# A change to a kernel

A Trainium2 kernel in raw Bass. Each change is traced through the code before it is run; then its result is given, and at the end why.

## The inputs

From the reference program:

~~~python
D_MODEL = 1024
BATCH = 1
SEQ = 256
DEPTH = 1
ATT_HEADS = 8
HEAD_DIM = 64
ATT_WIDTH = ATT_HEADS * HEAD_DIM
MOBA_BLOCK = 256
MOBA_TOPK = 3
MOBA_QCHUNK = 32
REL_BUCKETS = 32
REL_MAX_DIST = 128
SSM_WIDTH = D_MODEL // 2
SSM_GROUP = 16
SSM_GROUPS = SSM_WIDTH // SSM_GROUP
SSM_STATE = 64
DT_MIN = 1e-3
DT_MAX = 1e-1
N_BRANCH = 2
IN_WIDTH = 3 * ATT_WIDTH + SSM_WIDTH + N_BRANCH * D_MODEL
N_EXPERTS = 32
TOP_K = 4
D_FF = D_MODEL
SWIGLU_ALPHA = 1.702
SWIGLU_LIMIT = 7.0
MOE_BLOCK = 256
RMS_EPS = 1e-6
N_MOD = 6
kernel_name = "hybrid_s5_moba_moe_adaln_block"
_drawn_inputs = setup_inputs
def setup_inputs(seed: int = 0) -> dict:
    key = jax.random.key(seed)
    ks = iter(jax.random.split(key, 32))
    f32 = jnp.float32
    L, D, G, P, C = DEPTH, D_MODEL, SSM_GROUPS, SSM_STATE, SSM_GROUP
    def nrm(shape, scale):
        return jax.random.normal(next(ks), shape, f32) * scale
    return {
        "x": nrm((BATCH, SEQ, D), 1.0),
        "c": nrm((BATCH, D), 1.0),
        "rel_bias": nrm((REL_BUCKETS, ATT_HEADS), 0.5),
        "w_ada": nrm((L, D, N_MOD * D), 0.5 * D ** -0.5),
        "b_ada": nrm((L, N_MOD * D), 0.02),
        "g_pre_mix": 1.0 + nrm((L, D), 0.05),
        "g_post_mix": 1.0 + nrm((L, D), 0.05),
        "g_pre_ffn": 1.0 + nrm((L, D), 0.05),
        "g_post_ffn": 1.0 + nrm((L, D), 0.05),
        "w_in": nrm((L, D, IN_WIDTH), D ** -0.5),
        "ssm_a_re": -0.5 + nrm((L, G, P), 0.01),
        "ssm_a_im": math.pi * jnp.arange(P, dtype=f32)[None, None, :] + nrm((L, G, P), 0.01),
        "ssm_log_dt": jax.random.uniform(next(ks), (L, G), f32,
                                         minval=math.log(DT_MIN), maxval=math.log(DT_MAX)),
        "ssm_b_re": nrm((L, G, P, C), (2 * C) ** -0.5),
        "ssm_b_im": nrm((L, G, P, C), (2 * C) ** -0.5),
        "ssm_c_re": nrm((L, G, C, P), (2 * P) ** -0.5 * 4.0),
        "ssm_c_im": nrm((L, G, C, P), (2 * P) ** -0.5 * 4.0),
        "ssm_d": nrm((L, SSM_WIDTH), 1.0),
        "w_glu": nrm((L, SSM_WIDTH, 2 * SSM_WIDTH), SSM_WIDTH ** -0.5),
        "w_ssm_out": nrm((L, SSM_WIDTH, D), SSM_WIDTH ** -0.5),
        "w_att_out": nrm((L, ATT_WIDTH, D), ATT_WIDTH ** -0.5),
        "w_out": nrm((L, D, D), D ** -0.5),
        "w_router": nrm((L, D, N_EXPERTS), D ** -0.5),
        "b_router": nrm((L, N_EXPERTS), 0.01),
        "w_exp_in": nrm((L, N_EXPERTS, D, 2 * D_FF), D ** -0.5),
        "b_exp_in": nrm((L, N_EXPERTS, 2 * D_FF), 0.01),
        "w_exp_out": nrm((L, N_EXPERTS, D_FF, D), D_FF ** -0.5),
        "b_exp_out": nrm((L, N_EXPERTS, D), 0.01),
    }
def setup_inputs(seed=0):
    import zlib
    import numpy as np
    out = dict(_drawn_inputs(seed))
    spreads = {}
    factors = {'g_post_ffn': 4.236,
     'ssm_a_re': 6.972,
     'b_router': 4.014,
     'b_exp_in': 8.0,
     'b_exp_out': 8.0}
    for name, (base, spread) in spreads.items():
        noise = np.random.default_rng([zlib.crc32(name.encode()), seed]).standard_normal(out[name].shape)
        drawn = base * np.exp(spread * noise) if base else spread * noise
        out[name] = __import__('jax').numpy.asarray(drawn.astype(out[name].dtype))
    for name, factor in factors.items():
        out[name] = (out[name] * factor).astype(out[name].dtype)
    return out
~~~

## The kernel

This version passes the check below. Parts that the changes do not touch are left out, as marked.

~~~python
from contextlib import ExitStack
import math
import numpy as np
import concourse.bass as bass
from concourse import mybir
F32 = mybir.dt.float32
F32R = mybir.dt.float32r
I32 = mybir.dt.int32
U32 = mybir.dt.uint32
ALU = mybir.AluOpType
ACT = mybir.ActivationFunctionType
AX = mybir.AxisListType.X
P = 128
D = 1024
T = 256
TT = T // P
KD = D // P
HEADS, HD = 8, 64
AW = HEADS * HD
SW = D // 2
KS = SW // P
GROUPS, GC, GP = 32, 16, 64
ST = GROUPS * GP // P
BUCKETS, MAX_DIST = 32, 128
NE, TOPK, FF = 32, 4, 1024
CAP = {"B": P, "H": P // 2, "Q": P // 4}
UNIT = P // 2
LIMIT, ALPHA = 7.0, 1.702
EPS = 1e-6
MASKED = -1.0e30
NOWHERE = 1000.0
GELU_C = math.sqrt(2.0 / math.pi)
ROUND = 12582912.0
C_ID, C_ONE, C_TRI, C_IOTA = 0, P, 2 * P, 3 * P
C_EVEN = 4 * P
C_ODD = C_EVEN + 1
C_KEY = C_ODD + 1
C_KEYC = C_KEY + NE
C_E = C_KEYC + 1
C_RANK = C_E + 1
C_HALF = C_RANK + NE
C_DIAG = C_HALF + P
C_HOT = C_DIAG + NE
N_HOT = 2 * T - 1
C_QUART = C_HOT + N_HOT
C_N = C_QUART + 2 * P
MIX = ["sc1a", "sc1b", "sh1a", "sh1b", "u", "gt1a", "q", "gt1b", "k", "sh2a", "v", "sh2b", "ga0", "ga1",
       "sc2a", "gs0", "sc2b", "gs1", "gt2a", "glu", "gt2b", "ao", "so", "wo0", "wo1"]
ADA = ["sc1a", "sc1b", "sh1a", "sh1b", "gt1a", "gt1b", "sh2a", "sh2b", "sc2a", "sc2b", "gt2a", "gt2b"]
ADA_BANK = [4, 5, 4, 5, 3, 3, 3, 3, 0, 1, 0, 1]
SPLIT_ADA = 4
ADA_HEAD = {1: 8, 2: 9, 4: 10, 5: 11}
ADA_ROW = {n: 2 * ["sh1", "sc1", "gt1", "sh2", "sc2", "gt2"].index(n[:3]) + (n[3] == "b") for n in ADA}
MIX_SLOTS = 4
PW = 4096
GATHERS = ["B", "QQHH", "HHH", "QBQ", "HHH", "QBQ", "HHH", "QBQ", "HHH", "QBQ", "HQQ"]
KIND = "".join(GATHERS)
FIRST_OF = [sum(map(len, GATHERS[:g])) for g in range(len(GATHERS) + 1)]
GROUP_OF = [g for g, kinds in enumerate(GATHERS) for _ in kinds]
assert len(KIND) == NE and KIND[0] == "B"
WIDTH = [sum(CAP[k] for k in kinds) for kinds in GATHERS]
COLUMN = [sum(CAP[KIND[q]] for q in range(FIRST_OF[GROUP_OF[p]], FIRST_OF[GROUP_OF[p] + 1])
              if "BHQ".index(KIND[q]) < "BHQ".index(KIND[p]) or (KIND[q] == KIND[p] and q < p)) for p in range(NE)]
XE_W = max(WIDTH)
BY_SIZE = [p for kind in "BHQ" for p in range(NE) if KIND[p] == kind]
N_BIG, N_HALF = KIND.count("B"), KIND.count("H")
SLOTS = 15
SLOT_W = 2048
SLOT_AT = [8, 9, 10, 11, 2, 3, 4, 5, 6, 7, 0, 1, 12, 13, 14]
def parts(g):
    n = 512 // WIDTH[g]
    return [(g, k, n) for k in range(0, KD, n)]
ROUNDS = parts(0)
FIRST_ROUNDS = len(ROUNDS)
ROUNDS_AT = {p: [] for p in range(NE)}
for g in range(len(GATHERS) - 1):
    n = -(-len(parts(g + 1)) // len(GATHERS[g]))
    for t in range(len(GATHERS[g])):
        ROUNDS_AT[FIRST_OF[g] + t] = parts(g + 1)[n * t:n * t + n]
        ROUNDS += ROUNDS_AT[FIRST_OF[g] + t]
THROUGH = [sum(r[0] <= g for r in ROUNDS) for g in range(len(GATHERS))]
CHUNK = [sum(2 if q == "B" else 1 for q in KIND[:p]) for p in range(NE + 1)]
LOADS = [(0, "in", k) for k in range(8)] + [(0, "out", k) for k in range(4)] + [(1, "in", k) for k in range(8)]
for p in range(2, NE):
    LOADS += [(p, "in", k) for k in range(8)] + [(p - 1, "out", k) for k in range(4)]
LOADS += [(NE - 1, "out", k) for k in range(4)]
LOAD = {what: n for n, what in enumerate(LOADS)}
PASSES = -(-(T - CAP["Q"]) // UNIT)
FILLS = []
for name in MIX:
    if name in ("glu", "ao"):
        FILLS += [(name, b, "act") for b in range(4)]
    elif name == "so":
        FILLS += [(name, b, "dve") for b in range(4)]
    elif name not in ADA and name[:2] != "wo":
        FILLS += [(name, b, "act") for b in range(2)]
FILLS += [(f"wo{n}", a, "act") for a in range(TT) for n in range(2)]
FILL = {(name, b): f for f, (name, b, _) in enumerate(FILLS)}
def used_up(n):
    return 1 + max(f for f, (name, _, _) in enumerate(FILLS) if name == MIX[n])
def emptied(f):
    who = FILLS[f][2]
    return who, sum(x[2] == who for x in FILLS[:f + 1])
def constants():
    c = np.zeros((P, C_N), np.float32)
# ... lines 106 to 133 left out
class Steps:
    def __init__(self, eng, sem):
        self.eng, self.sem, self.n, self.at = eng, sem, 0, 0
    def do(self, ins):
        ins.then_inc(self.sem, 1)
        self.n += 1
    def settle(self):
        self.eng.wait_ge(self.sem, self.at + self.n)
def build(nc, x, c, rel_bias, w_ada, b_ada, g_pre_mix, g_post_mix, g_pre_ffn, g_post_ffn, w_in,
          ssm_a_re, ssm_a_im, ssm_log_dt, ssm_b_re, ssm_b_im, ssm_c_re, ssm_c_im, ssm_d, w_glu,
          w_ssm_out, w_att_out, w_out, w_router, b_router, w_exp_in, b_exp_in, w_exp_out, b_exp_out,
          const, bias_line, bias_rows, out):
    ctx = ExitStack()
    with ctx:
        def sb(name, shape, dt=F32):
            return ctx.enter_context(nc.sbuf_tensor(name, shape, dt))
        def sem(name):
            return ctx.enter_context(nc.semaphore(name))
        cst = sb("cst", [P, C_HOT])
        xs = sb("xs", [P, TT, D])
        hT = sb("hT", [P, KD, T])
        row_a = sb("row_a", [P, D])
        row_b = sb("row_b", [P, D])
        row_g = sb("row_g", [P, D])
        small = sb("small", [P, 832])
        flag = sb("flag", [P, 8], I32)
        idx = sb("idx", [P, TT, 8], U32)
        order = sb("order", [1, PASSES * NE], I32)
        with ExitStack() as mixer:
            ring = mixer.enter_context(nc.sbuf_tensor("ring", [P, MIX_SLOTS + 2, PW], F32))
            work = mixer.enter_context(nc.sbuf_tensor("work", [P, 19712], F32))
        ring_w = sb("ring_w", [P, SLOTS, SLOT_W])
        xe = sb("xe", [P, 2, KD, XE_W])
        aT = sb("aT", [P, 4, 4, P])
        pickT = sb("pickT", [P, 2, T])
        sel = sb("sel", [P, 2, 2 * P], F32R)
        sb("gap", [P, 512])
        route = sb("route", [P, 2048])
        sb("gap2", [P, 256])
        sb("row_g2_place", [P, D])
        b1_b2 = sb("b1_b2", [P, 2 * D])
        b1_raw, b2_place = b1_b2[:, 0:D], b1_b2[:, D:2 * D]
        y_out = b1_b2[:, :].rearrange("p (c n) -> p c n", c=4)
        b1_hl = sb("b1_hl", [P, D], F32R)
        quart = sb("quart", [P, 2 * P])
        psum = ctx.enter_context(nc.psum_tensor("psum", [P, 8, 512], F32))
        bank = [psum[:, i, :] for i in range(8)]
        bu_re, bu_im = psum[:, 0:2, 0:T], psum[:, 0:2, T:2 * T]
        at = [0]
        def carve(n):
            at[0] += n
            assert at[0] <= 19712
            return work[:, at[0] - n:at[0]]
        ident = cst[:, C_ID:C_ID + P]
        ones = cst[:, C_ONE:C_ONE + P]
# ... lines 189 to 215 left out
        BT = btct[:, 0:1024].rearrange("p (r j s) -> p r j s", r=2, j=4)
        CT = btct[:, 1024:2048].rearrange("p (r j s) -> p r j s", r=2, j=4)
# ... lines 218 to 245 left out
        def routing(n):
            ro[0] += n
            assert ro[0] <= 2048
            return route[:, ro[0] - n:ro[0]]
# ... lines 250 to 254 left out
        pick = routing(2 * TT * XE_W).rearrange("p (b a s) -> p b a s", b=2, a=TT)
# ... lines 256 to 263 left out
        h2 = hT[:, :, :].rearrange("p k t -> p (k t)").rearrange("p (a n) -> p a n", a=TT)
        y_fin = h2
        sm = [0]
        def little(n):
            sm[0] += n
            assert sm[0] <= 832
            return small[:, sm[0] - n:sm[0]]
# ... lines 271 to 293 left out
        w_in_sem = [sem(f"w_in{s}") for s in range(SLOTS)]
# ... lines 295 to 304 left out
        moe_in = sem("moe_in")
# ... lines 306 to 315 left out
        bu_done, bu_read, x_ready, y_done = sem("bu_done"), sem("bu_read"), sem("x_ready"), sem("y_done")
        y_read = sem("y_read")
        s_done, logits_ready, exp_done, probs_ready, p_turned, pT_ready = (
            sem("s_done"), sem("logits_ready"), sem("exp_done"), sem("probs_ready"), sem("p_turned"), sem("pT_ready"))
# ... lines 320 to 335 left out
        acc_ready = sem("acc_ready")
        x_pick, x_gathered, x_in_place, x_up, x_g, x_u, x_th, x_act, x_turned, x_aT, x_y, x_copied, x_done = (
            sem(f"x_{n}") for n in ("pick", "gathered", "in_place", "up", "g", "u", "th", "act", "turned", "aT", "y",
                                    "copied", "done"))
        out_ready, stored = sem("out_ready"), sem("stored")
        def broadcast(vec, n0, n1):
            return vec[0:1, n0:n1].broadcast_to([P, n1 - n0])
        def moe_source(e, which, k):
            if which == "in":
                return w_exp_in[0][e, k * P:(k + 1) * P, :].rearrange("o p n -> (o p) n")
            return w_exp_out[0][e, 2 * k * P:2 * (k + 1) * P, :].rearrange("o (p j) n -> (o p) (j n)", j=2)
        def slot_w(s):
            return ring_w[:, SLOT_AT[s], :]
        def freed(n):
            p, which, k = LOADS[n]
            if (which, k) == ("out", 3):
                return y_ready, p + 1
            s = n % SLOTS
            return w_free[s], sum(m % SLOTS == s and LOADS[m][1:] != ("out", 3) for m in range(n + 1))
        def is_big(p):
            return KIND[p] == "B"
        def act_width(p):
            return 256 if KIND[p] == "Q" else 512
        def acc(a, n):
            return bank[4 + n][:, a * 256:(a + 1) * 256]
        def by_tile(v):
            return v.rearrange("p (m t) -> p m t", m=2)
        def unit(eng, steps):
            steps.do(eng.tensor_tensor(n1, e_re, e_re, ALU.mult))
            steps.do(eng.tensor_tensor(n2, e_im, e_im, ALU.mult))
            steps.settle()
            steps.do(eng.tensor_tensor(n1, n1, n2, ALU.add))
            steps.settle()
            steps.do(eng.tensor_scalar(n1, n1, -0.5, 1.5, ALU.mult, ALU.add))
            steps.settle()
            steps.do(eng.tensor_tensor(e_re, e_re, n1, ALU.mult))
            steps.do(eng.tensor_tensor(e_im, e_im, n1, ALU.mult))
            steps.settle()
        def double(eng, steps, n, tiles):
            def over_t(v):
                v = v[:, tiles]
                return v.rearrange("p (s o) -> p s o", o=1).broadcast_to([P, tiles.stop - tiles.start, n])
# ... lines 378 to 388 left out
        def level(eng, steps, n):
            unit(eng, steps)
            double(eng, steps, n, slice(0, ST))
            steps.do(eng.tensor_tensor(n1, e_re, e_re, ALU.mult))
            steps.do(eng.tensor_tensor(n2, e_im, e_im, ALU.mult))
            steps.settle()
            steps.do(eng.tensor_tensor(e_im, e_re, e_im, ALU.mult))
            steps.settle()
            steps.do(eng.tensor_scalar(e_im, e_im, 2.0, None, ALU.mult))
            steps.do(eng.tensor_tensor(e_re, n1, n2, ALU.subtract))
            steps.settle()
        def slot(s, k):
            return ring[:, s, :].rearrange("p (k n) -> p k n", k=k)
        block = ctx.enter_context(nc.Block())
        @block.sync
        def _(sp):
# ... lines 405 to 427 left out
            for n, name in enumerate(MIX):
# ... lines 429 to 436 left out
                if n >= MIX_SLOTS:
                    before = MIX[n - MIX_SLOTS]
                    if before in ADA:
                        m = ADA.index(before)
                        sp.wait_ge(ada_done if m < SPLIT_ADA else ada_summed, m + 1)
                    else:
                        sp.wait_ge(fill_done, used_up(n - MIX_SLOTS))
                src, k = source(name)
                sp.dma_start(slot(s, k), src.rearrange("(k p) n -> p k n", p=P)).then_inc(slot_in[s], 16)
            def load(n, e):
                _, which, k = LOADS[n]
                if n >= SLOTS:
                    sp.wait_ge(*freed(n - SLOTS))
                sp.dma_start(slot_w(n % SLOTS), moe_source(e, which, k)).then_inc(w_in_sem[n % SLOTS], 16)
            sp.wait_ge(x_ready, 8)
            first = slice(0, 1)
            for n in range(4):
                load(n, first)
            for name, s in (("ao", 1), ("so", 2), ("wo0", 3), ("wo1", 0)):
                assert MIX.index(name) % MIX_SLOTS == s
                sp.wait_ge(fill_done, used_up(MIX.index(name)))
                n = SLOT_AT.index(2 * s)
                load(n, first)
                load(n + 1, first)
            sp.wait_ge(order_ready, 1)
            sp.wait_ge(x1_ready, TT)
            expert_at = {}
            for n in range(12, len(LOADS)):
                p = LOADS[n][0]
                if p and p not in expert_at:
                    expert_at[p] = bass.ds(sp.value_load(order[0:1, p:p + 1], min_val=0, max_val=NE - 1), 1)
                load(n, expert_at[p])
            sp.wait_ge(route_ready, 1)
            more = sp.value_load(flag[0:1, 0:1], min_val=0, max_val=1)
            with sp.If(more > 0):
                with sp.Fori(0, PASSES * NE) as f:
                    sp.wait_ge(x_done, f + 1)
                    e = bass.ds(sp.value_load(order[0:1, bass.ds(f, 1)], min_val=0, max_val=NE - 1), 1)
                    for s in range(12):
                        which, k = ("in", s) if s < 8 else ("out", s - 8)
                        sp.dma_start(slot_w(s), moe_source(e, which, k)).then_inc(w_in_sem[s], 16)
            for a in range(TT):
                sp.wait_ge(out_ready, a + 1)
                sp.dma_start(out[0, a * P:(a + 1) * P, :], xs[:, a, :]).then_inc(stored, 16)
            sp.wait_ge(stored, 16 * TT)
        @block.gpsimd
        def _(pool):
            G = Steps(pool, g_step)
            gtt = pool.tensor_tensor
            def gchain(ins):
                G.do(ins)
                G.settle()
# ... lines 489 to 492 left out
            def root(n, bias):
                gchain(pool.tensor_scalar(ms[:, n:n + 1], ss[:, n:n + 1], 1.0 / D, bias, ALU.mult, ALU.add))
                gtt(rstd[:, n:n + 1], ms[:, n:n + 1], nhalf[:, 0:1], ALU.pow).then_inc(rstd_ready, 1)
# ... lines 496 to 509 left out
            def bias_matrix(h):
                if h >= 2:
                    pool.wait_ge(logits_ready, h - 1)
                else:
                    pool.wait_ge(vcol_ready, 1)
                for a, (lo, hi) in enumerate(((0, P), (P, 3 * P))):
                    src = bass.AP(tensor=bias_rows.tensor, offset=h * P * 512 + T - 1 - a * P,
                                  ap=[[511, P], [1, hi - lo]])
                    pool.dma_start(bias_m[h % 2][:, lo:hi], src).then_inc(bias_in[h % 2], 16)
# ... lines 519 to 547 left out
            for h in range(3, HEADS):
                bias_matrix(h)
            pool.wait_ge(ada_done, len(ADA))
            pool.dma_start(b2all, b_exp_out[0]).then_inc(moe_in, 16)
            pool.dma_start(quart[:, :], const[:, C_QUART:C_N]).then_inc(moe_in, 16)
# ... lines 553 to 573 left out
        def _(pe):
            def arrive(name):
                n = MIX.index(name)
                pe.wait_ge(slot_in[n % MIX_SLOTS], 16 * (n // MIX_SLOTS + 1))
                return n % MIX_SLOTS
            def free_bank(f):
                if f >= 2:
                    who, count = emptied(f - 2)
                    pe.wait_ge(emptied_sem[who], count)
                return bank[4 + f % 2]
# ... lines 584 to 618 left out
            def tokens(name, a, lhs):
                s = MIX.index(name) % MIX_SLOTS
                f = FILL[(name, a)]
                out_b = free_bank(f)
                w = slot(s, 8)
                for k in range(KD):
                    mm = pe.matmul(out_b[:, :], lhs[:, k, a * P:(a + 1) * P], w[:, k, :],
                                   start=k == 0, stop=k == KD - 1)
                mm.then_inc(fill_done, 1)
# ... lines 628 to 700 left out
            def scores(h):
                if h >= 2:
                    pe.wait_ge(pT_ready, h - 1)
                if h == 0:
                    pe.wait_ge(act_emptied, emptied(FILL[("v", 1)])[1])
                r = 64 * (h % 2)
                o = bank[6 + h % 2]
                for a in range(TT):
                    mm = pe.matmul(o[:, a * P:a * P + (a + 1) * P], qT[r:r + 64, h // 2, a * P:(a + 1) * P],
                                   kT[r:r + 64, h // 2, 0:(a + 1) * P], start=True, stop=True,
                                   tile_position=(r, 0))
                mm.then_inc(s_done, 1)
            scores(0)
            scores(1)
            def values(h):
                pe.wait_ge(pT_ready, h + 1)
                if h % 2 == 0 and h >= 2:
                    pe.wait_ge(att_ready, h // 2)
                if h == 0:
                    pe.wait_ge(ada_emptied, 8)
                r = 64 * (h % 2)
                o = bank[3][r:r + 64, 0:T]
                pe.matmul(o, vv[:, 0, h * HD:(h + 1) * HD], pt_m[h % 2][:, 0:T], start=True, stop=False,
                          tile_position=(0, r))
                pe.matmul(o[:, P:T], vv[:, 1, h * HD:(h + 1) * HD], pt_m[h % 2][:, T:3 * P],
                          start=False, stop=True, tile_position=(0, r)).then_inc(pv_done, 1)
# ... lines 727 to 766 left out
            def turn_h2(a):
                pe.wait_ge(normed, TT + a + 1)
                for n in range(2):
                    if a:
                        pe.wait_ge(rT_ready, n + 1)
                    for k in range(4):
                        mm = pe.transpose(bank[6 + n][:, k * P:(k + 1) * P],
                                          h2[:, a, (4 * n + k) * P:(4 * n + k + 1) * P], ident)
                    mm.then_inc(h_turned, 1)
            def logits(a):
                pe.wait_ge(rT_ready, 2 * a + 2)
                for k in range(KD):
                    pe.matmul(bank[a][:, 0:NE], rT[:, k, a * P:(a + 1) * P], wr[:, k, :], start=k == 0, stop=False)
                pe.matmul(bank[a][:, 0:NE], ones[0:1, :], br[:, :], start=False, stop=True).then_inc(logit_done, 1)
            pe.wait_ge(ada_emptied, len(ADA))
            pe.wait_ge(moe_in, 128)
            turn_h2(0)
            logits(0)
            turn_h2(1)
            logits(1)
            pe.wait_ge(mask_ready, 1)
            pe.matmul(bank[3][:, 0:NE], tri, msk[:, 0, :], start=True, stop=True)
            pe.matmul(bank[3][:, NE:2 * NE], ones, msk[:, 0, :], start=True, stop=False)
            pe.matmul(bank[3][:, NE:2 * NE], tri, msk[:, 1, :], start=False, stop=True)
            pe.matmul(bank[3][:, 2 * NE:3 * NE], ones, msk[:, 0, :], start=True, stop=False)
            pe.matmul(bank[3][:, 2 * NE:3 * NE], ones, msk[:, 1, :], start=False, stop=True).then_inc(rank_done, 1)
            def gather(n, out_b):
                g, k0, k_n = ROUNDS[n]
                pe.wait_ge(pick_ready, g + 1)
                w = WIDTH[g]
                for j in range(k_n):
                    k = k0 + j
                    for a in range(TT):
                        mm = pe.matmul(out_b[:, j * w:(j + 1) * w], h2[:, a, k * P:(k + 1) * P], pick[:, g % 2, a, 0:w],
                                       start=a == 0, stop=a == TT - 1)
                mm.then_inc(gathered, 1)
            pe.wait_ge(rg_ready, 1)
            for a in range(TT):
                mm = pe.transpose(bank[2][0:2 * NE, a * P:(a + 1) * P], rg[:, a, :], ident)
            mm.then_inc(rg_turned, 1)
            for n in range(FIRST_ROUNDS):
                gather(n, bank[4 + n])
            pe.wait_ge(pos_ready, 1)
# ... lines 810 to 822 left out
            def begin_sums():
                for a in range(TT):
                    for n in range(4):
                        pe.matmul(acc(a, n), rgT[NE:2 * NE, a * P:(a + 1) * P], b2all[:, 256 * n:256 * n + 256],
                                  start=a == 0, stop=False, skip_group_check=True)
            left = [None]
            def shared_bank(copied, count):
                if left[0]:
                    pe.wait_ge(*left[0])
                left[0] = (copied, count)
                return bank[3]
            def arrived(p, which, k):
                n = LOAD[(p, which, k)]
                pe.wait_ge(w_in_sem[n % SLOTS], 16 * (n // SLOTS + 1))
                return slot_w(n % SLOTS), w_free[n % SLOTS]
            def up(p, h):
                c = CHUNK[p] + h
                if c:
                    pe.wait_ge(u_ready, c)
                if p > 1:
                    pe.wait_ge(y_copied, p - 1)
                if c == 0:
                    pe.wait_ge(perm_read, 1)
                g = GROUP_OF[p]
                pe.wait_ge(xe_in, THROUGH[g])
                rows = xe[:, g % 2, :, COLUMN[p]:COLUMN[p] + CAP[KIND[p]]]
                for k in range(8):
                    w, free = arrived(p, "in", k)
                    for b in range(2):
                        if is_big(p):
                            mm = pe.matmul(bank[b], rows[:, k, :], w[:, FF * b + 512 * h:FF * b + 512 * h + 512],
                                           start=k == 0, stop=False, skip_group_check=True)
                        elif KIND[p] == "H":
                            for n in range(2):
                                mm = pe.matmul(bank[b][64 * n:64 * n + 64, :], rows[:, k, :],
                                               w[:, FF * b + 512 * n:FF * b + 512 * n + 512], start=k == 0, stop=False,
                                               tile_position=(0, 64 * n), skip_group_check=True)
                        else:
                            for n in range(4):
                                mm = pe.matmul(bank[0][32 * n:32 * n + 32, 256 * b:256 * b + 256], rows[:, k, :],
                                               w[:, FF * b + 256 * n:FF * b + 256 * n + 256], start=k == 0 and b == 0, stop=False,
                                               tile_position=(0, 32 * n), skip_group_check=True)
                    if h == 1 or not is_big(p):
                        mm.then_inc(free, 1)
                pe.wait_ge(sel_ready, p + 1)
                for b in range(2):
                    if KIND[p] == "Q":
                        for i in range(2):
                            mm = pe.matmul(bank[0][:, 256 * b:256 * b + 256], sel[:, p % 2, i * P:(i + 1) * P],
                                           b1_hl[:, 512 * b + 256 * i:512 * b + 256 * i + 256], start=False, stop=i == 1,
                                           skip_group_check=True)
                    else:
                        half = slice(64 * h, 64 * h + 64) if is_big(p) else slice(0, P)
                        mm = pe.matmul(bank[b], sel[half, p % 2, 0:P], b1_hl[half, 512 * b:512 * b + 512],
                                       start=False, stop=True, skip_group_check=True)
                mm.then_inc(up_done, 1)
            def turn_act(p, h):
                c = CHUNK[p] + h
                out_b = shared_bank(aT_ready, c + 1)
                pe.wait_ge(act_ready, c + 1)
                for s in range(act_width(p) // 256):
                    for j in range(2):
                        q = 2 * s + j
                        mm = pe.transpose(out_b[:, q * P:(q + 1) * P], act_t[:, c % 2, 256 * s + j:256 * s + 256:2], ident)
                mm.then_inc(act_turned, 1)
# ... lines 888 to 917 left out
            def turn_pick(p):
                out_b = shared_bank(pickT_ready, p + 1)
                pe.wait_ge(pick_g_ready, p + 1)
                for a in range(TT):
                    mm = pe.transpose(out_b[:, a * P:(a + 1) * P], pick_g[:, a, :], ident)
                mm.then_inc(pick_turned, 1)
            def combine(p):
# ... lines 925 to 927 left out
                for a in range(TT):
                    turned = pickT[:, p % 2, a * P:(a + 1) * P]
                    for n in range(4):
# ... lines 931 to 933 left out
                        elif KIND[p] == "H":
                            m = 2 * (n % 2) + n // 2
                            rows = slice(64 * (n % 2), 64 * (n % 2) + 64)
                            mm = pe.matmul(acc(a, m), turned[rows], y_out[rows, c % 4, 256 * (m % 2):256 * (m % 2) + 256],
                                           start=False, stop=p == NE - 1, tile_position=(rows.start, 0), skip_group_check=True)
                        else:
                            rows = slice(32 * n, 32 * n + 32)
                            mm = pe.matmul(acc(a, n), turned[rows], y_out[rows, c % 4, 0:256],
                                           start=False, stop=p == NE - 1, tile_position=(rows.start, 0), skip_group_check=True)
                if p == NE - 1:
                    mm.then_inc(acc_ready, 1)
            gathers = iter(range(FIRST_ROUNDS, len(ROUNDS)))
            pe.wait_ge(b1_ready, 2)
            for p in range(NE):
                up(p, 0)
                if p == 0:
                    begin_sums()
                if p and is_big(p - 1):
                    turn_act(p - 1, 1)
                for s in range(4):
                    if p:
                        down(p - 1, s)
                    if s < len(ROUNDS_AT[p]):
                        n = next(gathers)
                        gather(n, shared_bank(xe_in, n + 1))
                    if s == max(2, len(ROUNDS_AT[p]) - 1):
                        turn_pick(p)
                turn_act(p, 0)
# ... lines 962 to 966 left out
                down(NE - 1, s)
            combine(NE - 1)
            pe.wait_ge(route_ready, 1)
            more = pe.value_load(flag[0:1, 0:1], min_val=0, max_val=1)
            with pe.If(more > 0):
                with pe.Fori(0, PASSES * NE) as f:
                    pe.wait_ge(x_pick, f + 1)
                    for k in range(8):
                        for a in range(TT):
                            pe.matmul(bank[3][:, k * 64:k * 64 + 64], h2[:, a, k * P:(k + 1) * P], pick[:, 0, a, 0:64],
                                      start=a == 0, stop=a == TT - 1)
                    for a in range(TT):
                        mm = pe.transpose(bank[2][:, a * P:(a + 1) * P], pick_g[:, a, :], ident)
                    mm.then_inc(x_gathered, 1)
                    pe.wait_ge(x_in_place, f + 1)
                    for s in range(8):
                        pe.wait_ge(w_in_sem[s], f * 16 + 16 * (sum(n % SLOTS == s for n in range(len(LOADS))) + 1))
                        for b in range(2):
                            for n in range(2):
                                pe.matmul(bank[b][64 * n:64 * n + 64, :], xe[:, 0, s, 0:64],
                                          slot_w(s)[:, FF * b + 512 * n:FF * b + 512 * n + 512], start=s == 0, stop=False,
                                          tile_position=(0, 64 * n), skip_group_check=True)
                    for b in range(2):
                        mm = pe.matmul(bank[b], sel[:, 0, 0:P], b1_hl[:, 512 * b:512 * b + 512], start=False, stop=True,
                                       skip_group_check=True)
                    mm.then_inc(x_up, 1)
                    pe.wait_ge(x_act, f + 1)
                    for s in range(2):
                        for j in range(2):
                            q = 2 * s + j
                            mm = pe.transpose(bank[3][:, q * P:(q + 1) * P], act_t[:, 0, 256 * s + j:256 * s + 256:2], ident)
                    mm.then_inc(x_turned, 1)
                    pe.wait_ge(x_aT, f + 1)
                    for s in range(4):
                        pe.wait_ge(w_in_sem[8 + s], f * 16 + 16 * (sum(n % SLOTS == 8 + s for n in range(len(LOADS))) + 1))
                        for j in range(2):
                            for n in range(2):
                                mm = pe.matmul(bank[2][64 * n:64 * n + 64, :],
                                               aT[:, 0, 2 * (s % 2) + j, 64 * (s // 2):64 * (s // 2) + 64],
                                               slot_w(8 + s)[:, D * j + 512 * n:D * j + 512 * n + 512],
                                               start=s == 0 and j == 0, stop=s == 3 and j == 1, tile_position=(0, 64 * n),
                                               skip_group_check=True)
                    mm.then_inc(x_y, 1)
                    pe.wait_ge(x_copied, f + 1)
# ... lines 1011 to 1018 left out
        def _(act):
# ... lines 1020 to 1041 left out
            for m, dst in enumerate((BT, CT)):
                act.wait_ge(bc_turned, m + 1)
                for r in range(2):
                    last = act.activation(dst[:, r, :, :].rearrange("p j s -> p (j s)"), bank[2 * m + r], ACT.Copy)
                last.then_inc(bc_ready, 1)
            for g in range(4):
                act.wait_ge(h_turned, g + 1)
                act.activation(hT[:, 2 * g:2 * g + 2, :].rearrange("p k t -> p (k t)"), bank[6 + g % 2][:, :],
                               ACT.Copy).then_inc(hT_ready, 1)
            def empty(name, b, dst, func=ACT.Copy, scale=1.0):
                f = FILL[(name, b)]
                act.wait_ge(fill_done, f + 1)
                act.activation(dst, bank[4 + f % 2][:, :], func, scale=scale).then_inc(act_emptied, 1)
            def two(view, b):
                return view[:, 2 * b:2 * b + 2, :].rearrange("p k t -> p (k t)")
# ... lines 1057 to 1066 left out
            def pair_out(j):
                act.wait_ge(pv_done, 2 * j + 2)
                act.activation(attT[:, j, :], bank[3][:, 0:T], ACT.Copy).then_inc(att_ready, 1)
# ... lines 1070 to 1096 left out
            def square_x1(n):
                act.wait_ge(x1_ready, n + 1)
                act.activation(junk, xs[:, n, :], ACT.Square, accum_out=ss[:, n:n + 1]).then_inc(x1_squares, 1)
                act.wait_ge(x1_squares, n + 1)
# ... lines 1101 to 1112 left out
            def turned(a):
                for n in range(2):
                    act.wait_ge(h_turned, 4 + 2 * a + n + 1)
                    act.activation(rT[:, 4 * n:4 * n + 4, a * P:(a + 1) * P],
                                   bank[6 + n].rearrange("p (k t) -> p k t", k=4), ACT.Copy).then_inc(rT_ready, 1)
# ... lines 1118 to 1131 left out
            def rows_in(n, in_b):
                act.wait_ge(gathered, n + 1)
                g, k0, k_n = ROUNDS[n]
                act.activation(xe[:, g % 2, k0:k0 + k_n, 0:WIDTH[g]],
                               in_b[:, 0:k_n * WIDTH[g]].rearrange("p (k s) -> p k s", k=k_n), ACT.Copy).then_inc(xe_in, 1)
            def gate_tanh(p, h):
                act.wait_ge(g_ready, CHUNK[p] + h + 1)
                w = act_width(p)
                act.activation(th_c[:, 0:w], g_c[:, 0:w], ACT.Tanh, scale=ALPHA / 2).then_inc(gate_th, 1)
            def act_in(p, h):
                c = CHUNK[p] + h
                act.wait_ge(act_turned, c + 1)
                w = act_width(p)
                act.activation(aT[:, c % 4, :, :].rearrange("p q s -> p (q s)")[:, 0:w], bank[3][:, 0:w], ACT.Copy
                               ).then_inc(aT_ready, 1)
            def pick_in(p):
                act.wait_ge(pick_turned, p + 1)
                act.activation(pickT[:, p % 2, :], bank[3][:, 0:T], ACT.Copy).then_inc(pickT_ready, 1)
            def y_in(p):
                act.wait_ge(y_ready, p + 1)
                for n in range(2 if is_big(p) else 1):
                    w = act_width(p)
                    last = act.activation(y_out[:, (CHUNK[p] + n) % 4, 0:w], bank[(2, 0)[n]][:, 0:w], ACT.Copy)
                last.then_inc(y_copied, 1)
            for n in range(FIRST_ROUNDS):
                rows_in(n, bank[4 + n])
# ... lines 1158 to 1190 left out
        def _(dve):
            V = Steps(dve, v_step)
            tt, ts, stt = dve.tensor_tensor, dve.tensor_scalar, dve.scalar_tensor_tensor
            def chain(ins):
                V.do(ins)
                V.settle()
# ... lines 1197 to 1205 left out
            for k in range(KD // 2):
                last = ts(cond_b[:, k, :], ones, cond_c[:, KD // 2 + k:KD // 2 + k + 1], None, ALU.mult)
            last.then_inc(cond_ready, 1)
            V.do(ts(lam, are, -1e-4, None, ALU.min))
            chain(tt(theta, aim, ldt, ALU.mult))
# ... lines 1211 to 1215 left out
            for cc in (6.28125, c2, rest - c2):
                chain(stt(theta, m1, -cc, theta, ALU.mult, ALU.add))
            ts(theta, theta, 3.1415925, -3.1415925, ALU.min, ALU.max).then_inc(theta_ready, 1)
            dve.wait_ge(sine_ready, 3)
            chain(tt(ec, ec, ec, ALU.mult))
# ... lines 1221 to 1241 left out
            def over_c(v):
                return v.rearrange("p (s o) -> p s o", o=1).broadcast_to([P, ST, GC])
            for r, (a, b, op) in enumerate(((0, 1, ALU.subtract), (1, 0, ALU.add))):
                V.do(tt(b_tmp, b_in[:, a, :, :], over_c(zre), ALU.mult))
                chain(tt(b_tmp2, b_in[:, b, :, :], over_c(zim), ALU.mult))
                for g in range(2):
                    rows = slice(64 * g, 64 * g + 64)
                    last = tt(b_bar[rows, r, :, GC * g:GC * g + GC], b_tmp[rows], b_tmp2[rows], op)
                    if r == 0 or g == 0:
                        chain(last)
            last.then_inc(bc_padded, 1)
            for r in range(2):
                for g in range(2):
                    last = ts(c_pad[:, r, :, 64 * g:64 * g + 64], c_in[:, r, :, :], cst[:, C_EVEN + g:C_EVEN + g + 1],
                              1.0 if r == 0 else -1.0, ALU.mult, ALU.mult)
            last.then_inc(bc_padded, 1)
            def sum_ada(n):
                name = ADA[n]
# ... lines 1260 to 1272 left out
            def empty_ada(n):
                name = ADA[n]
                src = bank[ADA_BANK[n]]
                dve.wait_ge(ada_done, n + 1)
                v = slice(512 * (name[3] == "b"), 512 * (name[3] == "b") + 512)
                if name[:2] == "sh":
                    dve.tensor_copy(row_b[:, v], src).then_inc(ada_emptied, 1)
                    return
                row, g_in = {"sc1": (row_a, g_pre_in), "gt1": (row_g, g_mix_in), "sc2": (row_a, g_ffn_in),
                             "gt2": (row_g2, g_post_in)}[name[:3]]
                dve.wait_ge(g_in, 16)
                stt(row[:, v], src, 1.0 if name[:2] == "sc" else 0.0, row[:, v], ALU.add, ALU.mult).then_inc(ada_emptied, 1)
            sum_ada(0)
            sum_ada(1)
# ... lines 1287 to 1291 left out
            for a in range(TT):
                last = stt(xs[:, a, :], xs[:, a, :], rstd[:, a:a + 1], row_a[:, :], ALU.mult, ALU.mult)
            last.then_inc(scaled, 1)
            dve.wait_ge(scaled, 1)
            def shift(half):
                dve.wait_ge(ada_done, 3 + half)
                v = slice(512 * half, 512 * half + 512)
                V.do(tt(xs[:, 0, v], xs[:, 0, v], bank[4 + half], ALU.add))
                tt(xs[:, 1, v], xs[:, 1, v], bank[4 + half], ALU.add).then_inc(normed, 1)
# ... lines 1301 to 1313 left out
            def skip(j):
                dve.wait_ge(y_done, 2 * j + 2)
                stt(uT[:, j, :], uT[:, j, :], dcol[:, j:j + 1], bank[2][:, 0:T],
                    ALU.mult, ALU.add).then_inc(y_read, 1)
            tp3 = by_tile(tp)
            for n in range(8):
# ... lines 1320 to 1337 left out
                for m in range(2):
                    decay = rho[:, 2 * n + m:2 * n + m + 1].broadcast_to([P, T])
                    for z in (zr, zi):
                        v = z[:, m * T:(m + 1) * T]
                        last = dve.tensor_tensor_scan(v, decay, v, 0.0, ALU.mult, ALU.add)
                        if m == 0 or z is zr:
                            V.do(last)
                last.then_inc(z_ready, 1)
                dve.wait_ge(z_ready, n + 1)
                if n % 2 == 0:
# ... lines 1348 to 1351 left out
            def gelu():
                skip(3)
                dve.wait_ge(y_read, 4)
                chain(tt(gt_, yv, yv, ALU.mult))
                chain(ts(gt_, gt_, 0.044715, 1.0, ALU.mult, ALU.add))
                tt(gt_, gt_, yv, ALU.mult).then_inc(gelu_in, 1)
# ... lines 1358 to 1396 left out
            dve.wait_ge(x_again, 16 * TT)
            dve.wait_ge(ada_emptied, len(ADA))
            for a in range(TT):
                dve.wait_ge(rstd_ready, TT + 2 * a + 1)
# ... lines 1401 to 1404 left out
                chain(stt(h2[:, a, :], xs[:, a, :], rstd[:, a:a + 1], row_a[:, :], ALU.mult, ALU.mult))
                tt(h2[:, a, :], h2[:, a, :], row_b[:, :], ALU.add).then_inc(normed, 1)
            def largest(a):
                dve.wait_ge(logit_done, a + 1)
                chain(dve.tensor_copy(lgr[:, a, :], bank[a][:, 0:NE]))
                chain(dve.max(top[:, a, :], lgr[:, a, :]))
                V.do(dve.max_index(idx[:, a, :], top[:, a, :], lgr[:, a, :]))
                ts(ms2[:, a:a + 1], top[:, a, 0:1], -1.0, None, ALU.mult).then_inc(top_ready, 1)
# ... lines 1413 to 1417 left out
            def by_choice(v):
                return v[:, :, 0:TOPK].rearrange("p a (j o) -> p a j o", o=1).broadcast_to([P, TT, TOPK, NE])
# ... lines 1420 to 1439 left out
            def picked():
                V.settle()
                dve.sem_inc(pick_ready, 1)
# ... lines 1443 to 1465 left out
            def spread(v, n):
                return v.rearrange("p (o s) -> p o s", o=1).broadcast_to([P, n, v.shape[1]])
# ... lines 1468 to 1483 left out
            def pick_gates(p):
                if p:
                    dve.wait_ge(pick_turned, p)
                for a in range(TT):
                    row, gate = rowp[:, a, p:p + 1], gatp[:, a, p:p + 1]
                    cap = CAP[KIND[p]]
                    last = ts(pick_g[:, a, :].rearrange("p (o s) -> p o s", s=cap), spread(iota[:, 0:cap], P // cap), row, gate,
                              ALU.is_equal, ALU.mult)
                    if a == 0:
                        V.do(last)
                last.then_inc(pick_g_ready, 1)
            def select(p):
                if p >= 2:
                    dve.wait_ge(up_done, CHUNK[p - 1])
                mask = {"B": ones, "H": cst[:, C_HALF:C_HALF + P], "Q": quart[:, :]}[KIND[p]]
                ts(sel[:, p % 2, 0:mask.shape[1]], mask, pos[:, p:p + 1], None, ALU.mult).then_inc(sel_ready, 1)
            def chunk(p, h):
# ... lines 1501 to 1506 left out
                ts(g, bank[0][:, 0:w], LIMIT, None, ALU.min).then_inc(g_ready, 1)
                ts(u, bank[0][:, 256:512] if KIND[p] == "Q" else bank[1], LIMIT, -LIMIT, ALU.min, ALU.max).then_inc(u_ready, 1)
                dve.wait_ge(g_ready, c + 1)
                dve.wait_ge(u_ready, c + 1)
# ... lines 1511 to 1532 left out
            with dve.If(more > 0):
# ... lines 1534 to 1543 left out
                with dve.Fori(0, PASSES * NE) as f:
# ... lines 1545 to 1552 left out
                    ts(g_c, bank[0], LIMIT, None, ALU.min).then_inc(x_g, 1)
                    ts(u_c, bank[1], LIMIT, -LIMIT, ALU.min, ALU.max).then_inc(x_u, 1)
                    dve.wait_ge(x_u, 2 * f + 1)
                    stt(u_c, u_c, 1.0, g_c, ALU.add, ALU.mult).then_inc(x_u, 1)
# ... lines 1557 to 1570 left out
_INS = ["x", "c", "rel_bias", "w_ada", "b_ada", "g_pre_mix", "g_post_mix", "g_pre_ffn", "g_post_ffn", "w_in",
        "ssm_a_re", "ssm_a_im", "ssm_log_dt", "ssm_b_re", "ssm_b_im", "ssm_c_re", "ssm_c_im", "ssm_d", "w_glu",
        "w_ssm_out", "w_att_out", "w_out", "w_router", "b_router", "w_exp_in", "b_exp_in", "w_exp_out", "b_exp_out"]
def kernel(**inputs):
# ... lines 1575 to 1578 left out
    for name in _INS:
        a = np.ascontiguousarray(inputs[name])
        arrays[f"in_{name}"] = a
        args.append(nc.dram_tensor(f"in_{name}", a.shape, mybir.dt.from_np(a.dtype), kind="ExternalInput").ap())
    arrays["in_const"] = constants()
    args.append(nc.dram_tensor("in_const", (P, C_N), F32, kind="ExternalInput").ap())
    args.append(nc.dram_tensor("bias_line", (HEADS, N_HOT), F32, kind="Internal").ap())
    args.append(nc.dram_tensor("bias_rows", (HEADS, P, 512), F32, kind="Internal").ap())
    args.append(nc.dram_tensor("out_0", (1, T, D), F32, kind="ExternalOutput").ap())
# ... lines 1588 to 1591 left out
~~~

## The check

Each version is built for the chip and then run in the instruction-level simulator with its race detector on. The run must end, and the outputs must be finite and agree with the reference within bounds. A version can fail by a data race, a semaphore race, a deadlock, NaN or inf, wrong values, a read of memory that it has not written, or a refusal by the build. The simulator fills memory that was never written with NaN and refuses most reads of bytes that still belong to an earlier tile.

## Change 1, to the kernel above

~~~diff
--- before.py
+++ after.py
@@ -64,9 +64,9 @@
 XE_W = max(WIDTH)
 BY_SIZE = [p for kind in "BHQ" for p in range(NE) if KIND[p] == kind]
 N_BIG, N_HALF = KIND.count("B"), KIND.count("H")
-SLOTS = 15
+SLOTS = 14
 SLOT_W = 2048
-SLOT_AT = [8, 9, 10, 11, 2, 3, 4, 5, 6, 7, 0, 1, 12, 13, 14]
+SLOT_AT = [8, 9, 10, 11, 2, 3, 4, 5, 6, 7, 0, 1, 12, 13]
 def parts(g):
     n = 512 // WIDTH[g]
     return [(g, k, n) for k in range(0, KD, n)]
@@ -163,6 +163,7 @@
             ring = mixer.enter_context(nc.sbuf_tensor("ring", [P, MIX_SLOTS + 2, PW], F32))
             work = mixer.enter_context(nc.sbuf_tensor("work", [P, 19712], F32))
         ring_w = sb("ring_w", [P, SLOTS, SLOT_W])
+        sb("gap0", [P, SLOT_W])
         xe = sb("xe", [P, 2, KD, XE_W])
         aT = sb("aT", [P, 4, 4, P])
         pickT = sb("pickT", [P, 2, T])
@@ -342,10 +343,13 @@
             return vec[0:1, n0:n1].broadcast_to([P, n1 - n0])
         def moe_source(e, which, k):
             if which == "in":
-                return w_exp_in[0][e, k * P:(k + 1) * P, :].rearrange("o p n -> (o p) n")
+                return w_exp_in[0][e, k * P:(k + 2) * P, :].rearrange("o (p j) n -> (o p) (j n)", j=2)
             return w_exp_out[0][e, 2 * k * P:2 * (k + 1) * P, :].rearrange("o (p j) n -> (o p) (j n)", j=2)
         def slot_w(s):
             return ring_w[:, SLOT_AT[s], :]
+        def arrivals(n):
+            s = n % SLOTS
+            return 16 * sum(m % SLOTS == s and not (LOADS[m][1] == "in" and LOADS[m][2] % 2) for m in range(n + 1))
         def freed(n):
             p, which, k = LOADS[n]
             if (which, k) == ("out", 3):
@@ -445,6 +449,17 @@
                 sp.dma_start(slot(s, k), src.rearrange("(k p) n -> p k n", p=P)).then_inc(slot_in[s], 16)
             def load(n, e):
                 _, which, k = LOADS[n]
+                if which == "in":
+                    if k % 2:
+                        return
+                    if n >= SLOTS:
+                        sp.wait_ge(*freed(n - SLOTS))
+                        sp.wait_ge(*freed(n + 1 - SLOTS))
+                    s = SLOT_AT[n % SLOTS]
+                    assert SLOT_AT[(n + 1) % SLOTS] == s + 1
+                    sp.dma_start(ring_w[:, s:s + 2, :].rearrange("p s n -> p (s n)"), moe_source(e, which, k)
+                                 ).then_inc(w_in_sem[n % SLOTS], 16)
+                    return
                 if n >= SLOTS:
                     sp.wait_ge(*freed(n - SLOTS))
                 sp.dma_start(slot_w(n % SLOTS), moe_source(e, which, k)).then_inc(w_in_sem[n % SLOTS], 16)
@@ -472,9 +487,12 @@
                 with sp.Fori(0, PASSES * NE) as f:
                     sp.wait_ge(x_done, f + 1)
                     e = bass.ds(sp.value_load(order[0:1, bass.ds(f, 1)], min_val=0, max_val=NE - 1), 1)
-                    for s in range(12):
-                        which, k = ("in", s) if s < 8 else ("out", s - 8)
-                        sp.dma_start(slot_w(s), moe_source(e, which, k)).then_inc(w_in_sem[s], 16)
+                    for s in range(0, 8, 2):
+                        at = SLOT_AT[s]
+                        sp.dma_start(ring_w[:, at:at + 2, :].rearrange("p s n -> p (s n)"), moe_source(e, "in", s)
+                                     ).then_inc(w_in_sem[s], 16)
+                    for s in range(8, 12):
+                        sp.dma_start(slot_w(s), moe_source(e, "out", s - 8)).then_inc(w_in_sem[s], 16)
             for a in range(TT):
                 sp.wait_ge(out_ready, a + 1)
                 sp.dma_start(out[0, a * P:(a + 1) * P, :], xs[:, a, :]).then_inc(stored, 16)
@@ -790,6 +808,9 @@
             pe.matmul(bank[3][:, NE:2 * NE], tri, msk[:, 1, :], start=False, stop=True)
             pe.matmul(bank[3][:, 2 * NE:3 * NE], ones, msk[:, 0, :], start=True, stop=False)
             pe.matmul(bank[3][:, 2 * NE:3 * NE], ones, msk[:, 1, :], start=False, stop=True).then_inc(rank_done, 1)
+            def h2_part(a, k):
+                first = 2 * P * (k // 2) + k % 2
+                return h2[:, a, first:2 * P * (k // 2 + 1):2]
             def gather(n, out_b):
                 g, k0, k_n = ROUNDS[n]
                 pe.wait_ge(pick_ready, g + 1)
@@ -797,7 +818,7 @@
                 for j in range(k_n):
                     k = k0 + j
                     for a in range(TT):
-                        mm = pe.matmul(out_b[:, j * w:(j + 1) * w], h2[:, a, k * P:(k + 1) * P], pick[:, g % 2, a, 0:w],
+                        mm = pe.matmul(out_b[:, j * w:(j + 1) * w], h2_part(a, k), pick[:, g % 2, a, 0:w],
                                        start=a == 0, stop=a == TT - 1)
                 mm.then_inc(gathered, 1)
             pe.wait_ge(rg_ready, 1)
@@ -833,7 +854,8 @@
                 return bank[3]
             def arrived(p, which, k):
                 n = LOAD[(p, which, k)]
-                pe.wait_ge(w_in_sem[n % SLOTS], 16 * (n // SLOTS + 1))
+                led = k - k % 2 if which == "in" else k
+                pe.wait_ge(w_in_sem[LOAD[(p, which, led)] % SLOTS], arrivals(LOAD[(p, which, led)]))
                 return slot_w(n % SLOTS), w_free[n % SLOTS]
             def up(p, h):
                 c = CHUNK[p] + h
@@ -973,14 +995,16 @@
                     pe.wait_ge(x_pick, f + 1)
                     for k in range(8):
                         for a in range(TT):
-                            pe.matmul(bank[3][:, k * 64:k * 64 + 64], h2[:, a, k * P:(k + 1) * P], pick[:, 0, a, 0:64],
+                            pe.matmul(bank[3][:, k * 64:k * 64 + 64], h2_part(a, k), pick[:, 0, a, 0:64],
                                       start=a == 0, stop=a == TT - 1)
                     for a in range(TT):
                         mm = pe.transpose(bank[2][:, a * P:(a + 1) * P], pick_g[:, a, :], ident)
                     mm.then_inc(x_gathered, 1)
                     pe.wait_ge(x_in_place, f + 1)
                     for s in range(8):
-                        pe.wait_ge(w_in_sem[s], f * 16 + 16 * (sum(n % SLOTS == s for n in range(len(LOADS))) + 1))
+                        led = s - s % 2
+                        last = max(n for n in range(len(LOADS)) if n % SLOTS == led)
+                        pe.wait_ge(w_in_sem[led], f * 16 + arrivals(last) + 16)
                         for b in range(2):
                             for n in range(2):
                                 pe.matmul(bank[b][64 * n:64 * n + 64, :], xe[:, 0, s, 0:64],
@@ -998,7 +1022,8 @@
                     mm.then_inc(x_turned, 1)
                     pe.wait_ge(x_aT, f + 1)
                     for s in range(4):
-                        pe.wait_ge(w_in_sem[8 + s], f * 16 + 16 * (sum(n % SLOTS == 8 + s for n in range(len(LOADS))) + 1))
+                        last = max(n for n in range(len(LOADS)) if n % SLOTS == 8 + s)
+                        pe.wait_ge(w_in_sem[8 + s], f * 16 + arrivals(last) + 16)
                         for j in range(2):
                             for n in range(2):
                                 mm = pe.matmul(bank[2][64 * n:64 * n + 64, :],
~~~

### Trace

1. The diff, hunk by hunk.
- `SLOTS` goes from 15 to 14 and `SLOT_AT` loses 14: `ring_w` shape, the number of `w_in_sem` and `w_free`, every `n % SLOTS`.
- `gap0` of `[P, 2048]` is added after `ring_w`: SBUF addresses.
- `moe_source` "in" takes 256 rows, two per partition: source `[128, 4096]`.
- `arrivals(n)` is new: the count on `w_in_sem[n % 14]`.
- `load`: an even "in" load fills two slots after two `freed` waits, an odd one returns.
- SP overflow loop: four double loads on `w_in_sem[0, 2, 4, 6]`, four single loads on slots 8 to 11.
- `h2_part(a, k)` is new: a step-2 slice of `h2`.
- `gather` uses it as stationary operand.
- `arrived` waits on the even load of the pair.
- PE overflow loop: `h2_part`, and new wait values for "in" and "out" slots.

2. Space. `ring_w` shrinks by 2048 × 4 = 8192 bytes per partition and `gap0` adds 8192. `xe` and all later tensors keep their addresses over `ring` and `work`. Nothing reads `gap0`.

3. Does an "in" pair ever straddle the ring's end or a break in `SLOT_AT`? `LOADS` is made of groups of 8 and 4 starting at 0, so `n` and `k` have equal parity and `len(LOADS)` = 32 × 12 = 384. With 14 slots an even `n` gives an even slot index. The pairs of `SLOT_AT` are (8,9), (10,11), (2,3), (4,5), (6,7), (0,1), (12,13). Each is adjacent, so `assert SLOT_AT[(n + 1) % SLOTS] == s + 1` holds. For n = 12, `(1, "in", 0)` goes to places 12 and 13. For n = 14 it goes to 8 and 9.

4. Shapes and layout. `w_exp_in[0]` is `[32, 1024, 2048]`. Rows `k*P:(k+2)*P` for k = 6 are 768:1024, in bounds. After `"o (p j) n -> (o p) (j n)"`, partition p holds rows 128k + 2p and 128k + 2p + 1, 16 KiB contiguous. The destination `ring_w[:, s:s + 2, :]` flattened is `[128, 4096]`, so place s holds row 128k + 2p and place s + 1 holds row 128k + 2p + 1. Does the gathered activation match? `h2_part(a, 0)` is `0:256:2`, features 2p. `h2_part(a, 1)` is `1:256:2`, features 2p + 1. `h2_part(a, 6)` is `768:1024:2` and `h2_part(a, 7)` is `769:1024:2`. Each has 128 columns, which become output partitions, so `xe[p, ., k, .]` holds feature 256(k//2) + 2p + k%2. For k = 6 the weight row is 768 + 2p, for k = 7 it is 769 + 2p. `arrived` still returns `slot_w(n % SLOTS)` of the own `n`. The contraction pairs the right rows.

5. Is the strided stationary operand legal? It is fp32 in SBUF, partitions from dim 0, a step of 2 elements inside the row, start aligned to 4 bytes. The last element of a = 1, k = 7 is column 1023 of the second half of `hT`, inside the tensor. The Trainium skill, "TensorE: Matmul & The Clock Gate", mentions strided weight columns only under fast weight load. It gives a step range only for fast weight load, which fp32 does not use. `h2` is written by the same DVE lines as before and read at the same points in `gather`, so the writer-to-reader order is unchanged.

6. Preloads over the mixer's ring. `for n in range(4): load(n, first)` now issues n = 0 (places 8, 9) and n = 2 (places 10, 11), the same bytes after the same `sp.wait_ge(x_ready, 8)`. For "ao", `SLOT_AT.index(2)` = 4: load 4 fills places 2 and 3, which are `ring` slot 1, behind `fill_done`, and load 5 returns. For "so", n = 6 fills places 4 and 5. For "wo0", n = 8 and 9 are "out" loads, single, into places 6 and 7. For "wo1", n = 10 and 11 go to places 0 and 1. Loads 12 and 13 fill places 12 and 13 after `order_ready` and `x1_ready`, as before.

7. Arrival counts. Slot 0 receives n = 0 ("in" 0), 14 (`(1, "in", 2)`), 28 (`(1, "out", 0)`): `arrivals` gives 16, 32, 48, one DMA each. Slot 1 has n = 1 and 15 (odd "in", no DMA) and n = 29 (`(1, "out", 1)`): `arrivals(29)` = 16, and it is the first DMA on `w_in_sem[1]`. Slot 9 has n = 9 (out, 16), 23 (`(2, "in", 3)`, skipped), 37 (`(3, "in", 5)`, skipped). The last load, 383, is `(31, "out", 3)` on slot 383 − 378 = 5, counted over the "out" loads of that slot. Even slots always get a DMA per visit. The counts agree with the increments.

8. Can two DMAs be in flight on one `w_in_sem`? The Trainium skill, "DMA: Bandwidth & Descriptors", warns that early completions of a second DMA can fill the count of the first. Load n waits on `freed(n - 14)`, which PE increments on a matmul that follows its wait on that slot's previous value. For an odd slot the previous DMA can lie further back and was also awaited before a later free. One DMA per semaphore is outstanding.

9. Overwrite of a slot still being read. A double load waits on `freed(n - 14)` and `freed(n + 1 - 14)`. Load 14 waits on `w_free[0]` ≥ 1 and `w_free[1]` ≥ 1, both from `mm.then_inc(free, 1)` in `up(0, 1)`. Load 24, `(2, "in", 4)`, waits on `freed(10)` = `w_free[10]` ≥ 1 and `freed(11)` = `y_ready` ≥ 1. `up` still frees odd slots under their own `n`, so the sums in `freed` hold. Single load 29 overwrites the odd half written by load 14 and waits on `freed(15)` = `w_free[1]` ≥ 2, from the matmul that read it.

10. Deadlock with the smaller ring? PE uses in(0), in(1), out(0), in(2), out(1) and so on. Load n needs only the release of n − 14 and n − 13. `up(1, 0)` needs loads 12 to 19, which need frees 0 to 5 from `up(0, 1)`. That call is not printed before `turn_act(0, 0)`, so it can only come in the lines left out after it, and the earlier version had the same need (load 15 on free 0). `up(2, 0)` needs loads 20 to 27: frees 6, 7, out(0) 8 to 11 from `down(0, s)`, and 12, 13 from `up(1, 0)`. All come earlier in PE order. In the middle, in(p) at 12p − 4 to 12p + 3 needs frees up to 12p − 10, within in(p − 1) and out(p − 3). out(p − 1) at 12p + 4 to 12p + 7 needs 12p − 10 to 12p − 7: the tail of in(p − 1) and out(p − 2) k = 0, 1. No wait points forward. The one big expert is p = 0, and its eight slots are preloaded together.

11. Overflow loop. For s = 0 and 1, `led` = 0, `last` = 378, `arrivals(378)` = 16 × 28 = 448, and trip f needs 448 + 16(f + 1), one DMA per trip on `w_in_sem[0]`. Slot 9 needs its "out" count plus 16(f + 1). `slot_w(s)` for odd s is the second half of the pair. The `at = SLOT_AT[s]` binding is local to the SP function, whose printed lines use no `at[0]`. `x_done` gates the loads as before.

12. Left out: `down`, the creation of `w_free`, lines 962 to 966. `down` is not touched by the diff, and "out" loads keep their layout.

13. Weighing. Layout and counts close on printed lines, frees and order only together with lines left out, such as `down`. The riskiest new access is the double DMA writing place s + 1, closed by `sp.wait_ge(*freed(n + 1 - SLOTS))`. PE's read of that half is closed by the wait on `arrivals(LOAD[(p, which, led)])`. The forecast is a pass.

Verdict before the run: it passes the check (chance of passing: 88 in 100).

### Result

The version passed the check.

## Why change 1 passed

A near version failed with a data race:

~~~text
RaceCondition: Single-core race (core 0)
WRITE(work) without proper synchronization with prior op WRITE(b1_b2) that updates moe_in to 16, but this WRITE only waited on moe_in >= 0. The prior op is SDMA packets on SWDGE queue 0 (qPoolDynamic) engines 0,1,2,3,4,5,6,7,8,9,10,11,12,13,14,15 (#10 on engine 0).
Prior Instruction I-2375 :  PL DMACopy wait:S[y_done]>=8 out=[dt.float32@b1_b2_set:[[2048, 32], [512, 2], [1, 512]]] in=[dt.float32@in_b_exp_in_set:[[1024, 64], [1, 1], [1, 512]]] queue=qPoolDynamic mode=Copy oob_is_err=True cce_op=AluOpType.bypass single_packet=False ant_dge_precooked=False  update:S[moe_in]+=16
[cut]
~~~

From that version to this one:

~~~diff
--- before.py
+++ after.py
@@ -164,4 +164,5 @@
             work = mixer.enter_context(nc.sbuf_tensor("work", [P, 19712], F32))
         ring_w = sb("ring_w", [P, SLOTS, SLOT_W])
+        sb("gap0", [P, SLOT_W])
         xe = sb("xe", [P, 2, KD, XE_W])
         aT = sb("aT", [P, 4, 4, P])
~~~

`ring` and `work` are freed when `with ExitStack() as mixer` closes, so `ring_w` and the later tensors reuse their bytes. The hand-written waits fit those addresses only. `SLOTS = 14` shortens `ring_w` by 2048 fp32 columns (8192 bytes per partition), and `sb("gap0", [P, SLOT_W])` puts them back.

With back-to-back packing assumed and `XE_W` = 192, `work` starts 24576 columns above the base of `ring` and `b1_b2` starts at 40704. `b1_raw` then covers `work` columns 16128 to 17152, as in the original kernel. Without `gap0` it slides to 14080 to 15104.

The near version's message fits this. I-2375 loads `b_exp_in` into `b1_b2` after `y_done>=8`, and a write to `work` that never waits on `moe_in` hits the same bytes. The message does not name that write and the `carve` lines are left out. It is likely a mixer buffer still in use after `y_done` reaches 8. The same DMA stands in the passing kernel, protected by its address: it lands where that wait is enough.

The deciding rule comes from the message and the code: a DMA's write and a later write to shared bytes need the DMA's completion ordered between them, as by a semaphore wait, whatever the tensors are called. The paired loads hold through `sp.wait_ge(*freed(n + 1 - SLOTS))` and `arrivals`. On the chip: not run.

The trace in hindsight. Step 2 decided it: `gap0` keeps later tensors at their addresses. Step 13 ranked the double DMA riskiest, while the near version failed on the layout.

Step 10 has two false statements. "The one big expert is p = 0": `KIND` holds five, p = 0, 9, 15, 21 and 27. "needs frees up to 12p − 10": the last is 12p + 3 − 14 = 12p − 11, which is 13 for p = 2. The result settles that the four overlooked big experts do not deadlock the 14-slot ring in the simulator.

Step 10 placed `up(0, 1)` in left-out lines, and steps 9 and 10 rested on the unseen `down`. Step 5's strided operand was accepted by the build.

To carry over. In raw Bass, when a tensor allocated over a freed scope changes size, recompute the address of every later tensor against the old tenants, or confirm that padding keeps them fixed. The existing waits cover only the old overlaps.
